# A change to a kernel

A Trainium2 kernel in Tile for eight cores. Each change is traced through the code before it is run; then its result is given, and at the end why.

## The inputs

From the reference program:

~~~python
D_MODEL = 1024
BATCH = 1
SEQ = 1024
DEPTH = 1
MIX_WIDTH = D_MODEL
POOL_WIDTH = D_MODEL // 4
POOL_WINDOWS = (2, 4, 8, 16)
POOL_GROUP = POOL_WIDTH // len(POOL_WINDOWS)
HEAD_DIM = 64
ATTN_WIDTH = MIX_WIDTH - POOL_WIDTH
N_HEADS = ATTN_WIDTH // HEAD_DIM
DILATED_CONFIGS = ((128, 1), (512, 4), (2048, 16))
BLOCK = 128
ROPE_THETA = 10000.0
IN_WIDTH = POOL_WIDTH + 3 * ATTN_WIDTH
_FF_RAW = -(-8 * D_MODEL // 3)
D_FF = ((_FF_RAW + 255) // 256) * 256
EPS = 1e-6
kernel_name = "hybrid_pool_dilated_attn_block"
_drawn_inputs = setup_float32
def setup_float32(seed: int = 0) -> dict:
    key = jax.random.key(0)
    ks = jax.random.split(key, 13)
    f32 = jnp.float32
    nrm = lambda k, shape, s: jax.random.normal(k, shape, f32) * s
    return {
        "x": jax.random.normal(ks[0], (BATCH, SEQ, D_MODEL), f32),
        "ln_pre_mix": 1.0 + nrm(ks[1], (DEPTH, D_MODEL), 0.05),
        "w_in": nrm(ks[2], (DEPTH, D_MODEL, IN_WIDTH), D_MODEL ** -0.5),
        "w_pool": nrm(ks[3], (DEPTH, len(POOL_WINDOWS), POOL_GROUP, POOL_GROUP), POOL_GROUP ** -0.5),
        "pool_scale": 1.0 + nrm(ks[4], (DEPTH, POOL_WIDTH), 0.1),
        "w_out": nrm(ks[5], (DEPTH, MIX_WIDTH, D_MODEL), MIX_WIDTH ** -0.5),
        "ln_post_mix": 1.0 + nrm(ks[6], (DEPTH, D_MODEL), 0.05),
        "ln_pre_ffn": 1.0 + nrm(ks[7], (DEPTH, D_MODEL), 0.05),
        "w_gate": nrm(ks[8], (DEPTH, D_MODEL, D_FF), D_MODEL ** -0.5),
        "w_up": nrm(ks[9], (DEPTH, D_MODEL, D_FF), D_MODEL ** -0.5),
        "w_down": nrm(ks[10], (DEPTH, D_FF, D_MODEL), D_FF ** -0.5),
        "ln_post_ffn": 1.0 + nrm(ks[11], (DEPTH, D_MODEL), 0.05),
    }
def setup_float32(seed=0):
    import zlib
    import numpy as np
    out = dict(_drawn_inputs(seed))
    spreads = {}
    factors = {}
    for name, (base, spread) in spreads.items():
        noise = np.random.default_rng([zlib.crc32(name.encode()), seed]).standard_normal(out[name].shape)
        drawn = base * np.exp(spread * noise) if base else spread * noise
        out[name] = __import__('jax').numpy.asarray(drawn.astype(out[name].dtype))
    for name, factor in factors.items():
        out[name] = (out[name] * factor).astype(out[name].dtype)
    return out
def setup_inputs():
    return {k: jnp.asarray(v).astype(jnp.bfloat16) for k, v in setup_float32(0).items()}
~~~

## The kernel

This version passes the check below.

~~~python
import math
import ml_dtypes
import numpy as np
import concourse.bass as bass
from concourse import mybir
from concourse.replica_groups import get_cc_xor_peer_info
BF = mybir.dt.bfloat16
F32 = mybir.dt.float32
ALU = mybir.AluOpType
ACT = mybir.ActivationFunctionType
NB = ml_dtypes.bfloat16
G8 = [list(range(8))]
NEG = -1.0e30
DFF = 2816
FC = DFF // 8
CT = (128, 128, 96)
PACE = 3
def input_shard_spec():
    a = ("core_a", "core_b", "hbm")
    return {
        "w_gate": (None, None, a),
        "w_up": (None, None, a),
        "w_pool": (None, ("core_a", "core_b"), None, None),
        "pool_scale": (None, ("core_a", "core_b")),
    }
def _count(d):
    c = ((d >= 0) & (d <= 128)).astype(np.int64)
    c += (d >= 0) & (d <= 512) & (d % 4 == 0)
    c += (d >= 0) & (d % 16 == 0)
    return c
def _log_factors():
    l2, l3 = 8 * math.log(2.0), 8 * math.log(3.0)
    best = None
    for i in range(128):
        a = 1.0 + i / 128.0
        b2 = float(np.float32(l2 / a).astype(NB))
        b3 = float(np.float32(l3 / a).astype(NB))
        e = max(abs(a * b2 - l2), abs(a * b3 - l3))
        if best is None or e < best[0]:
            best = (e, a, b2, b3)
    return best[1:]
def _tables():
    a, b2, b3 = _log_factors()
    val = np.array([NEG, 0.0, b2, b3])
    hard = np.array([NEG, 0.0, 0.0, 0.0])
    p = np.arange(128)
    eye = np.eye(128)
    common = {}
    common["ident"] = eye
    t64 = p % 64
    common["pair"] = (t64[:, None] == t64[None, :]) / 1024.0
    common["aid"] = a * eye
    common["nid"] = -eye
    common["pair4"] = (p[:, None] % 32 == p[None, :] % 32) / 1024.0
    m = np.arange(512)
    common["lba"] = val[_count(m[None, :] - p[:, None])]
    common["mba"] = hard[_count(p[:, None] + 384 - m[None, :])]
    common["mca"] = hard[_count(512 + 4 * (p[:, None] % 32 + 96 - np.arange(224)[None, :]))]
    def far(a):
        cnt = _count(512 + 4 * (a[None, :] - p[:, None]))
        return val[np.where((a[None, :] < 32) & (p[:, None] >= 96), 0, cnt)]
    common["lca"] = far(p)
    pos = np.arange(1024)
    freqs = 10000.0 ** (-np.arange(32) * (2.0 / 64))
    ang = pos[:, None] * freqs[None, :]
    cc = np.concatenate([np.cos(ang), np.cos(ang)], 1).reshape(8, 128, 64).transpose(1, 0, 2).reshape(128, 512)
    ss = np.concatenate([-np.sin(ang), np.sin(ang)], 1).reshape(8, 128, 64).transpose(1, 0, 2).reshape(128, 512)
    common["cc"] = cc
    common["ss"] = ss
    per = []
    for pid in range(8):
        g, b = pid // 2, pid % 2
        fp = np.arange(64)
        tl = 64 * (fp // 32) + 32 * b + fp % 32
        d = {}
        d["sel"] = (p[:, None] == tl[None, :]).astype(float)
        rel = np.arange(4)
        q = (128 * rel[:, None] + tl[None, :]).reshape(-1)
        qq = np.concatenate([256 + tl, 384 + tl])
        u = np.arange(64)
        au = 32 * (u // 16) + 16 * (u % 16 // 8) + 8 * b + u % 8
        win = (2, 4, 8, 16)[g]
        bc = ((p[:, None] <= tl[None, :]) & (p[:, None] > tl[None, :] - win)).astype(float)
        same = (p[:, None] == tl[None, :]).astype(float)
        d["bc0"] = bc / np.minimum(tl + 1, win)[None, :] - same
        d["bc"] = bc / win - same
        d["bp"] = ((p[:, None] - 128) > (tl[None, :] - win)).astype(float) / win
        d["mbb"] = hard[_count(qq[:, None] - m[None, :])]
        d["lbb"] = val[_count(q[None, :] - p[:, None])]
        d["mcb"] = hard[_count(512 + 4 * (au[p % 32][:, None] + 64 - np.arange(192)[None, :]))]
        d["lcb"] = far(au)
        per.append(d)
    def pack(d):
        off, o = {}, 0
        for k, v in d.items():
            off[k] = (o, v.shape[1])
            o += v.shape[1]
        return np.concatenate([v for v in d.values()], 1).astype(np.float32).astype(NB), off
    ca, coff = pack(common)
    pa = [pack(d) for d in per]
    return ca, coff, np.stack([x[0] for x in pa]), pa[0][1]
def kernel(tc, ins, outs):
    nc = tc.nc
    out = outs[0]
    cnp, coff, pnp, poff = _tables()
    ctab = nc.inline_tensor(cnp, name="ctab")
    ptab = nc.inline_tensor(pnp, name="ptab")
    x = ins["x"][0]
    ET = mybir.EngineType
    with (
        tc.manual_schedule(engines={ET.SP, ET.PE}),
        tc.sbuf_pool(name="const", bufs=1) as cp,
        tc.sbuf_pool(name="work", bufs=2) as wp,
        tc.sbuf_pool(name="pp", bufs=4) as ppool,
        tc.psum_pool(name="psw", bufs=5) as psw,
        tc.psum_pool(name="pst", bufs=1) as pst,
        tc.psum_pool(name="psv", bufs=2) as psv,
    ):
        def W(dt=F32, cols=512):
            return psw.tile([128, cols], dt, name="w", tag="w")
        def T(dt=F32, cols=512):
            return pst.tile([128, cols], dt, name="t", tag="t")
        ct = cp.tile([128, cnp.shape[1]], BF, name="ct")
        pt = cp.tile([128, pnp.shape[2]], BF, name="pt")
        def C(k):
            o, n = coff[k]
            return ct[:, o:o + n]
        def P(k):
            o, n = poff[k]
            return pt[:, o:o + n]
        w1 = cp.tile([128, 8, 448], BF, name="w1")
        g1 = cp.tile([128, 8], BF, name="g1")
        xo = cp.tile([128, 2, 512], BF, name="xo")
        gpm = cp.tile([128, 512], BF, name="gpm")
        gpf = cp.tile([128, 512], BF, name="gpf")
        gpf4 = cp.tile([128, 256], BF, name="gpf4")
        x24 = cp.tile([128, 2, 256], F32, name="x24")
        g2 = cp.tile([128, 8], BF, name="g2")
        wpool = cp.tile([64, 64], BF, name="wpool")
        psc = cp.tile([128, 1], BF, name="psc")
        psc32 = cp.tile([128, 1], F32, name="psc32")
        wo = cp.tile([128, 8, 1024], BF, name="wo")
        wgu = cp.tile([128, 8, 2 * FC], BF, name="wgu")
        wd = cp.tile([128, 8, 3, 1024], BF, name="wd")
        xt = cp.tile([128, 4, 1024], BF, name="xt")
        SYNC = mybir.DependencyInfo(mybir.DependencyClass.Sync, mybir.DependencyReason.SCHED_ONLY)
        paced = []
        def load(o, i, pace=PACE):
            d = nc.sync.dma_start(out=o, in_=i)
            if pace and len(paced) >= pace:
                tc.add_manual_dep(d.ins, paced[-pace].ins.name, SYNC, reason="pace")
            paced.append(d)
            return d
        def load_c(k0, k1, **kw):
            a, b = coff[k0][0], coff[k1][0] + coff[k1][1]
            load(ct[:, a:b], ctab[:, a:b], **kw)
        def load_x(t, eng=None):
            if eng is None:
                load(xt[:, t, :], x[128 * t:128 * t + 128, :], pace=False)
            else:
                eng.dma_start(out=xt[:, t, :], in_=x[128 * t:128 * t + 128, :])
        load_c("ident", "pair", pace=False)
        load_x(0, nc.scalar)
        nc.scalar.dma_start(out=g1[:], in_=ins["ln_pre_mix"][0].rearrange("(k p) -> p k", p=128))
        nc.scalar.preload_act_table_set("natural_log_exp_and_others")
        pid = nc.sync.partition_id()
        grp = pid // 2
        def load_p(k0, k1, **kw):
            a, b = poff[k0][0], poff[k1][0] + poff[k1][1]
            load(pt[:, a:b], ptab[bass.ds(pid, 1), :, a:b].rearrange("a p f -> (a p) f"), **kw)
        def load_w(slot, col):
            load(w1[:, :, slot * 64:(slot + 1) * 64],
                 ins["w_in"][0][:, bass.ds(col, 64)].rearrange("(k p) n -> p k n", p=128), pace=False)
        def load_xo(h):
            for n in range(2):
                load(xo[64 * n:64 * n + 64, h, :],
                     x[512 * h:512 * h + 512, n * 512:(n + 1) * 512][bass.ds(pid * 64, 64)], pace=False)
        load_w(0, pid * 64 + 256)
        load_w(1, pid * 64 + 1024)
        load_w(2, grp * 64 + 768)
        load_w(3, grp * 64 + 1536)
        load_x(1)
        load_xo(1)
        load_w(4, pid * 64 + 1792)
        load_w(5, grp * 64 + 2304)
        load_w(6, grp * 64)
        load_c("cc", "ss", pace=False)
        load_x(2)
        load_x(3)
        load_p("sel", "sel", pace=False)
        load_c("aid", "pair4", pace=False)
        load_c("mba", "mba", pace=False)
        load_p("bc0", "bp", pace=False)
        load_p("mbb", "mbb", pace=False)
        nc.scalar.dma_start(out=wpool[:], in_=ins["w_pool"][0, 0])
        nc.scalar.dma_start(out=psc[64:128, :], in_=ins["pool_scale"][0].rearrange("(p o) -> p o", o=1))
        load_c("lba", "lba", pace=False)
        load_p("lbb", "lbb", pace=False)
        load(g2[:], ins["ln_pre_ffn"][0].rearrange("(k p) -> p k", p=128), pace=False)
        load_c("mca", "lca", pace=False)
        load_p("mcb", "lcb", pace=False)
        load_xo(0)
        for n in range(2):
            load(gpm[64 * n:64 * n + 64, :], ins["ln_post_mix"][0:1, n * 512:(n + 1) * 512].broadcast_to([64, 512]))
        wout = ins["w_out"][0]
        for q in range(4):
            load(wo[0:64, 2 * q:2 * q + 2, :], wout[256 + 128 * q:384 + 128 * q, :].rearrange("(k p) n -> p k n", p=64))
        for q in range(2):
            load(wo[64:128, 2 * q:2 * q + 2, :], wout[768 + 128 * q:896 + 128 * q, :].rearrange("(k p) n -> p k n", p=64))
        for q in range(2):
            load(wo[64:128, 4 + 2 * q:6 + 2 * q, :], wout[128 * q:128 + 128 * q, :].rearrange("(k p) n -> p k n", p=64))
        for q in range(2):
            for nm, a, b, o in (("w_gate", 0, FC, 0), ("w_up", 0, FC - 32, FC + 32), ("w_up", FC - 32, FC, FC)):
                load(wgu[:, 4 * q:4 * q + 4, o:o + b - a], ins[nm][0][512 * q:512 * q + 512, a:b].rearrange("(k p) n -> p k n", p=128), pace=2)
        def load_wd(r0, r1, after=None):
            for r in range(r0, r1):
                base = ins["w_down"][0][r * FC:(r + 1) * FC, :]
                for c, m in enumerate(CT):
                    d = load(wd[0:m, r, c, :], base[c * 128:c * 128 + m, :], pace=2 if after is None else 3)
                    if after is not None and r == r0 and c == 0:
                        tc.add_manual_dep(d.ins, after.ins.name, SYNC, reason="load order")
        def load_gpf():
            for n in range(2):
                load(gpf[64 * n:64 * n + 64, :], ins["ln_post_ffn"][0:1, n * 512:(n + 1) * 512].broadcast_to([64, 512]))
            for n in range(4):
                load(gpf4[32 * n:32 * n + 32, :], ins["ln_post_ffn"][0:1, n * 256:(n + 1) * 256].broadcast_to([32, 256]))
        load_wd(0, 3)
        gm05 = cp.tile([128, 64], F32, name="gm05")
        nc.gpsimd.memset(gm05[:], -0.5)
        pairf = cp.tile([128, 128], F32, name="pairf")
        idf = cp.tile([128, 64], F32, name="idf")
        idp = cp.tile([128, 128], F32, name="idp")
        pair4f = cp.tile([128, 128], F32, name="pair4f")
        kq = cp.tile([65, 3, 1024], BF, name="kq")
        kqb = cp.tile([65, 512], BF, name="kqb")
        QA, KA, KB = 0, 1, 2
        vv = cp.tile([128, 8, 5, 64], BF, name="vv")
        nc.gpsimd.memset(kq[64:65, KA:KB + 1, :], 1.0)
        nc.gpsimd.memset(vv[:, :, 1, :], 1.0)
        vc = cp.tile([128, 4, 3, 64], BF, name="vc")
        nc.gpsimd.memset(vc[:, :, 1, :], 1.0)
        act = cp.tile([128, 2, 3, 512], BF, name="act")
        nc.gpsimd.memset(act[96:128, :, 2, :], 0.0)
        hT = [[cp.tile([128, 8, 256], BF, name=f"hT{h}{q}") for q in range(2)] for h in range(2)]
        KORD = (0, 1, 4, 5, 2, 3, 6, 7)
        def rpow(src, n=1):
            e = wp.tile([128, n], F32, name="re", tag=f"re{n}", bufs=4)
            r = wp.tile([128, n], F32, name="rr", tag=f"rr{n}", bufs=4)
            with tc.high_priority():
                nc.vector.tensor_scalar(out=e[:], in0=src, scalar1=1e-6, scalar2=None, op0=ALU.add)
                nc.gpsimd.tensor_tensor(out=r[:], in0=e[:], in1=gm05[:, 0:n], op=ALU.pow)
            return r
        sq = []
        def ssq(src):
            junk = wp.tile([128, 1024], BF, name="junkr", tag="junkr", bufs=1)
            s = wp.tile([128, 1], F32, name="rs", tag="rs", bufs=4)
            sq.append(nc.scalar.activation(out=junk[:, 0:src.shape[1]], in_=src, func=ACT.Square, accum_out=s[:]))
            return s
        warm = cp.tile([128, 512], BF, name="warm")
        nc.vector.memset(warm[:], 0.0)
        def warmup(n, ps=None):
            if ps is None:
                ps = W()
            for _ in range(n):
                nc.tensor.matmul(ps[:], warm[:, 0:128], warm[:], start=True, stop=True)
        rtok = cp.tile([128, 8], F32, name="rtok")
        xT = [hT[0][q][:].rearrange("p r f -> p (r f)").rearrange("p (k t) -> p k t", k=4) for q in range(2)]
        def hslice(h, k):
            return hT[h][k % 4 // 2][:].rearrange("p r (j n t) -> p r j n t", j=2, n=2)[:, :, k % 2, k // 4, :]
        def tnorm(t):
            s = ssq(xt[:, t, :])
            e = wp.tile([128, 1], F32, name="se", tag="se", bufs=4)
            nc.vector.tensor_scalar(out=e[:], in0=s[:], scalar1=1.0 / 1024.0, scalar2=1e-6, op0=ALU.mult, op1=ALU.add)
            nc.gpsimd.tensor_tensor(out=rtok[:, t:t + 1], in0=e[:], in1=gm05[:, 0:1], op=ALU.pow)
        def xpose(t):
            ps = W(BF, 1024)
            for k in range(8):
                nc.tensor.transpose(ps[:, k * 128:(k + 1) * 128], xt[:, t, k * 128:(k + 1) * 128], C("ident"))
            i = t % 4
            for q in range(2):
                nc.vector.tensor_mul(
                    out=xT[q][:, :, 128 * i:128 * i + 128],
                    in0=ps[:, 512 * q:512 * q + 512].rearrange("p (k t) -> p k t", k=4),
                    in1=g1[:, 4 * q:4 * q + 4].unsqueeze(2).broadcast_to([128, 4, 128]))
        qks = {}
        def pmm(ps, t, c0, c1):
            h, i = t // 4, t % 4
            for k in range(8) if h == 0 else KORD:
                f = dict(start=(k == 0), stop=(k == 7))
                if h == 0:
                    nc.tensor.matmul(ps[:, 0:c1 - c0], xT[k // 4][:, k % 4, 128 * i:128 * i + 128], w1[:, k, c0:c1], **f)
                else:
                    for r in range(2):
                        nc.tensor.matmul(ps[64 * r:64 * r + 64, 0:c1 - c0], hslice(1, k)[:, 2 * i + r, :], w1[:, k, c0:c1], **f)
        def pscale(t):
            return rtok[:, t:t + 1] if t < 4 else 1.0
        def projq(t):
            ps = W()
            pmm(ps, t, 0, 256)
            pr = wp.tile([128, 256], BF, name="pr", tag="pr")
            nc.scalar.activation(out=pr[:], in_=ps[:, 0:256], func=ACT.Copy, scale=pscale(t))
            t1 = wp.tile([128, 4, 64], BF, name="t1", tag="t1")
            t2 = wp.tile([128, 4, 64], BF, name="t2", tag="t2")
            qk = wp.tile([128, 4, 64], BF, name="qk", tag="qk", bufs=3)
            pr4 = pr[:].rearrange("p (h d) -> p h d", h=4)
            ccb = C("cc")[:, t * 64:(t + 1) * 64].unsqueeze(1).broadcast_to([128, 4, 64])
            nc.gpsimd.tensor_mul(out=t1[:], in0=pr4, in1=ccb)
            for hf in range(2):
                ssb = C("ss")[:, t * 64 + 32 * hf:t * 64 + 32 * hf + 32].unsqueeze(1).broadcast_to([128, 4, 32])
                nc.vector.tensor_mul(out=t2[:, :, 32 * hf:32 * hf + 32], in0=pr4[:, :, 32 - 32 * hf:64 - 32 * hf], in1=ssb)
            nc.vector.tensor_add(out=qk[:], in0=t1[:], in1=t2[:])
            qks[t] = qk
        def projv(t):
            ps = W()
            pmm(ps, t, 256, 448)
            nc.scalar.activation(out=vv[:, t, 0:5:2, :], in_=ps[:, 0:192].rearrange("p (a b) -> p a b", a=3),
                                 func=ACT.Copy, scale=pscale(t))
        pre = {}
        def pre1():
            ps = T()
            nc.tensor.matmul(ps[:, 0:1], pairf[:], pre["s"][:], start=True, stop=True)
            r = rpow(ps[:, 0:1])
            hb = wp.tile([128, 512], BF, name="xg", tag="xg")
            nc.vector.tensor_scalar(out=hb[:], in0=xo[:, 1, :], scalar1=r[:], scalar2=None, op0=ALU.mult)
            pre["hb"] = hb
        def pre2():
            ps = W(BF, 1024)
            for j in range(4):
                nc.tensor.transpose(ps[:, j * 128:(j + 1) * 128], pre["hb"][:, j * 128:(j + 1) * 128], C("ident"))
            for q in range(2):
                nc.vector.tensor_mul(
                    out=h2s[1][q][:].rearrange("p (j n t) -> p j n t", j=2, n=2),
                    in0=ps[:, 256 * q:256 * q + 256].rearrange("p (j n t) -> p j n t", j=2, n=2),
                    in1=g1[:].rearrange("p (n j) -> p j n", n=2)[:, 2 * q:2 * q + 2].unsqueeze(3).broadcast_to([128, 2, 2, 64]))
        def proj(t):
            projq(t)
            projv(t)
        def flip(t):
            qk = qks.pop(t)
            pq = W()
            for i, (hh, rhs, n) in enumerate(((0, C("ident"), 128), (1, C("ident"), 128), (3, C("ident"), 128), (2, P("sel"), 64))):
                nc.tensor.matmul(pq[0:64, i * 128:i * 128 + n], qk[:, hh, :], rhs, start=True, stop=True)
            nc.scalar.copy(out=kq[0:64, :, t * 128:(t + 1) * 128], in_=pq[0:64, 0:384].rearrange("p (a b) -> p a b", a=3))
            nc.scalar.copy(out=kqb[0:64, t * 64:(t + 1) * 64], in_=pq[0:64, 384:448])
        mxh = cp.tile([128, 16], BF, name="mxh")
        nats = {}
        def natmm(key, lhsT, kslot, k0, n):
            ps = W()
            nc.tensor.matmul(ps[:, 0:n], lhsT, kq[0:64, kslot, k0:k0 + n], start=True, stop=True)
            nats[key] = ps
        def nattr(key, bias, n, col):
            ps = nats.pop(key)
            jk = wp.tile([128, 512], BF, name="jk", tag="jk", bufs=1)
            nc.vector.tensor_tensor_reduce(
                out=jk[:, 0:n], in0=ps[:, 0:n], in1=bias, scale=1.0,
                scalar=accs.pop(key, NEG), op0=ALU.add, op1=ALU.max, accum_out=mxh[:, col:col + 1])
        def byclass(ap):
            return ap.rearrange("p (a c) -> p c a", c=4)
        def maxfar(lhsT, kslot, bias, acc):
            ps = W()
            for c in range(4):
                nc.tensor.matmul(ps[32 * c:32 * c + 32, 0:128], byclass(lhsT)[:, c], byclass(kq[0:64, kslot, 0:512])[:, c],
                                 start=True, stop=True, tile_position=(0, 32 * c))
            jk = wp.tile([128, 512], BF, name="jk", tag="jk", bufs=1)
            nc.vector.tensor_tensor_reduce(
                out=jk[:, 0:128], in0=ps[:, 0:128], in1=bias, scale=1.0,
                scalar=NEG, op0=ALU.add, op1=ALU.max, accum_out=acc)
        accs = {}
        farmax = cp.tile([128, 6], F32, name="farmax")
        farnat = cp.tile([128, 6], F32, name="farnat")
        SLOT = {("A", 4): 0, ("A", 5): 1, ("B", 2): 2, ("A", 6): 3, ("A", 7): 4, ("B", 3): 5}
        def fA(i):
            j = SLOT["A", i]
            maxfar(kq[0:64, QA, i * 128:(i + 1) * 128], KA, C("mca")[:, 96 - 32 * (i - 4):224 - 32 * (i - 4)], farmax[:, j:j + 1])
        def fB(u):
            j = SLOT["B", u]
            maxfar(kqb[0:64, u * 128:(u + 1) * 128], KB, P("mcb")[:, 64 - 64 * (u - 2):192 - 64 * (u - 2)], farmax[:, j:j + 1])
        def unclass(*keys):
            js = [SLOT[k] for k in keys]
            a, b = js[0], js[-1] + 1
            ps = T()
            nc.tensor.matmul(ps[:, 0:b - a], idp[:], farmax[:, a:b], start=True, stop=True)
            with tc.high_priority():
                nc.vector.tensor_copy(out=farnat[:, a:b], in_=ps[:, 0:b - a])
            for k, j in zip(keys, js):
                accs[k] = farnat[:, j:j + 1]
        def rangeA(i):
            k0 = 384 if i == 4 else 512 * (i // 4)
            return k0, 128 * (i + 1) - k0
        def rangeB(u):
            k0 = 384 if u == 2 else 512 * (u // 2)
            return k0, 256 * (u + 1) - k0
        def nA(i):
            k0, n = rangeA(i)
            natmm(("A", i), kq[0:64, QA, i * 128:(i + 1) * 128], KA, k0, n)
        def nB(u):
            k0, n = rangeB(u)
            natmm(("B", u), kqb[0:64, u * 128:(u + 1) * 128], KB, k0, n)
        def tA(i):
            n = rangeA(i)[1]
            nattr(("A", i), C("mba")[:, 512 - n:512], n, i)
        def tB(u):
            n = rangeB(u)[1]
            nattr(("B", u), P("mbb")[:, 512 - n:512], n, 8 + u)
        def mA(i):
            nA(i)
            tA(i)
        def mB(u):
            nB(u)
            tB(u)
        def vperm():
            ps = W()
            for c in range(4):
                for t in range(4):
                    nc.tensor.matmul(ps[32 * t:32 * t + 32, 128 * c:128 * c + 128], byclass(C("ident"))[:, c], vv[:, t, 0:3:2, :],
                                     start=True, stop=True, tile_position=(0, 32 * t))
            nc.scalar.copy(out=vc[:, :, 0:3:2, :], in_=ps[:].rearrange("p (c a d) -> p c a d", c=4, a=2))
        def rows(h):
            row = W()
            for i in range(4):
                nc.tensor.matmul(row[64:65, i * 128:(i + 1) * 128], mxh[:, 4 * h + i:4 * h + i + 1], C("nid"), start=True, stop=True)
            nc.scalar.copy(out=kq[64:65, QA, 512 * h:512 * h + 512], in_=row[64:65, :])
            row = W()
            for u in range(2):
                nc.tensor.matmul(row[64:65, u * 128:(u + 1) * 128], mxh[:, 8 + 2 * h + u:9 + 2 * h + u], C("nid"), start=True, stop=True)
            nc.vector.tensor_copy(out=kqb[64:65, 256 * h:256 * h + 256], in_=row[64:65, 0:256])
        class Attn:
            def __init__(self, h, send):
                self.h, self.send = h, send
                self.nj = 4 * h + 4
                self.oa = psv.tile([128, 512], F32, name="oa", tag="v")
                self.ob = psv.tile([128, 512], F32, name="ob", tag="v")
                self.p = {}
            def sfar(self):
                sa, sb = W(), W()
                nc.tensor.matmul(sa[:], C("aid"), C("lca").unsqueeze(1).broadcast_to([128, 4, 128]), start=True, stop=False)
                for c in range(4):
                    nc.tensor.matmul(sa[:, 128 * c:128 * c + 128], byclass(kq[:, KA, 0:512])[:, c], byclass(kq[:, QA, 512:1024])[:, c], start=False, stop=(c == 3))
                nc.tensor.matmul(sb[:, 0:256], C("aid"), P("lcb").unsqueeze(1).broadcast_to([128, 4, 64]), start=True, stop=False)
                for c in range(4):
                    nc.tensor.matmul(sb[:, 64 * c:64 * c + 64], byclass(kq[:, KB, 0:512])[:, c], byclass(kqb[:, 256:512])[:, c], start=False, stop=(c == 3))
                pa = ppool.tile([128, 768], BF, name="pa", tag="pa")
                nc.scalar.activation(out=pa[:, 0:512], in_=sa[:], func=ACT.Exp, scale=0.125)
                nc.scalar.activation(out=pa[:, 512:768], in_=sb[:, 0:256], func=ACT.Exp, scale=0.125)
                self.p["far"] = pa
            def vfar(self):
                pa = self.p.pop("far")
                for c in range(4):
                    nc.tensor.matmul(byclass(self.oa[:])[:, c], vc[:, c, 0:2, :], pa[:, 128 * c:128 * c + 128], start=(c == 0), stop=False)
                for c in range(4):
                    nc.tensor.matmul(byclass(self.ob[:, 0:256])[:, c], vc[:, c, 1:3, :], pa[:, 512 + 64 * c:576 + 64 * c], start=(c == 0), stop=False)
            def s(self, j):
                h = self.h
                lo = 128 * max(0, j - 4 * h)
                hi = 128 if j < 4 * h else 512
                na, m0 = hi - lo, max(0, 512 * h - 128 * j)
                nb, lb, mb0 = na // 2, lo // 2, m0 // 2
                one = na + nb <= 512
                sa = W()
                sb = sa[:, na:na + nb] if one else W()[:, 0:nb]
                nc.tensor.matmul(sa[:, 0:na], C("aid"), C("lba")[:, m0:m0 + na], start=True, stop=False)
                nc.tensor.matmul(sa[:, 0:na], kq[:, KA, j * 128:(j + 1) * 128], kq[:, QA, 512 * h + lo:512 * h + hi], start=False, stop=True)
                nc.tensor.matmul(sb, C("aid"), P("lbb")[:, mb0:mb0 + nb], start=True, stop=False)
                nc.tensor.matmul(sb, kq[:, KB, j * 128:(j + 1) * 128], kqb[:, 256 * h + lb:256 * h + lb + nb], start=False, stop=True)
                pa = ppool.tile([128, 768], BF, name="pa", tag="pa")
                nc.scalar.activation(out=pa[:, 0:na + nb if one else na], in_=sa[:, 0:na + nb if one else na], func=ACT.Exp, scale=0.125)
                if not one:
                    nc.scalar.activation(out=pa[:, na:na + nb], in_=sb, func=ACT.Exp, scale=0.125)
                self.p[j] = (pa, lo, na)
            def v(self, j):
                pa, lo, na = self.p.pop(j)
                a, b = j == 0, j == self.nj - 1
                nb, lb = na // 2, lo // 2
                nc.tensor.matmul(self.oa[:, lo:lo + na], vv[:, j, 0:2, :], pa[:, 0:na], start=a, stop=b)
                nc.tensor.matmul(self.ob[:, lb:lb + nb], vv[:, j, 1:3, :], pa[:, na:na + nb], start=a, stop=b)
            def fin(self):
                sA, sB, _ = self.send
                oa, ob = self.oa, self.ob
                rd = wp.tile([128, 512], F32, name="rd", tag="rd")
                with tc.high_priority():
                    nc.scalar.activation(out=rd[64:128, :], in_=oa[64:128, :], func=ACT.Ln)
                    first = nc.scalar.activation(out=rd[64:128, :], in_=rd[64:128, :], func=ACT.Exp, scale=-1.0)
                    nc.vector.tensor_mul(out=sA[0:64].rearrange("p s t -> p (s t)"), in0=oa[0:64, :], in1=rd[64:128, :])
                second = nc.scalar.activation(out=rd[0:64, 0:256], in_=ob[0:64, 0:256], func=ACT.Ln)
                tc.add_manual_dep(second.ins, first.ins.name, NOSYNC, reason="engine order")
                nc.scalar.activation(out=rd[0:64, 0:256], in_=rd[0:64, 0:256], func=ACT.Exp, scale=-1.0)
                nc.vector.tensor_mul(out=sB[64:128].rearrange("p s t -> p (s t)"), in0=ob[64:128, 0:256], in1=rd[0:64, 0:256])
        pool_d = {}
        def pool_a(h):
            ps = W()
            for i in range(4):
                t = 4 * h + i
                nc.tensor.matmul(ps[0:64, i * 64:(i + 1) * 64], vv[:, t, 4, :], P("bc0") if t == 0 else P("bc"), start=True, stop=(t == 0))
                if t > 0:
                    nc.tensor.matmul(ps[0:64, i * 64:(i + 1) * 64], vv[:, t - 1, 4, :], P("bp"), start=False, stop=True)
            dt = wp.tile([64, 256], BF, name="dt", tag="dt")
            nc.scalar.copy(out=dt[:], in_=ps[0:64, 0:256])
            pool_d[h] = dt
        def pool_b(h):
            py = W()
            nc.tensor.matmul(py[64:128, 0:256], wpool[:], pool_d[h][:], start=True, stop=True)
            nc.scalar.activation(out=sends[h][2][64:128].rearrange("p s t -> p (s t)"), in_=py[64:128, 0:256],
                                 func=ACT.Copy, scale=psc32[64:128, :])
        sends = [(cp.tile([128, 8, 64], BF, name=f"sA{h}"), cp.tile([128, 8, 32], BF, name=f"sB{h}"),
                  cp.tile([128, 8, 32], BF, name=f"sC{h}")) for h in range(2)]
        LA = [cp.tile([128, 8, 64], BF, name=f"LA{h}") for h in range(2)]
        x2s = [cp.tile([128, 512], F32, name=f"x2{h}") for h in range(2)]
        h2s = [[cp.tile([128, 256], BF, name=f"h2{h}{q}") for q in range(2)] for h in range(2)]
        rc2 = [cp.tile([128, 8, 3, 64], BF, name=f"rc2{h}") for h in range(2)]
        yos = [cp.tile([128, 512], BF, name=f"yo{h}") for h in range(2)]
        NOSYNC = mybir.DependencyInfo(mybir.DependencyClass.NoSync, mybir.DependencyReason.DATA)
        sent = []
        def send(cc, *args, **kw):
            inc = cc.remote_dma_broadcast_einops(*args, **kw)
            t = cc.last_trigger
            if sent:
                tc.add_manual_dep(t.ins, sent[-1].ins.name, NOSYNC, reason="send order")
            sent.append(t)
            return inc
        def exch1(h):
            sA, sB, sC = sends[h]
            L = LA[h]
            lv = L[64:128].rearrange("p (x g) (m f) -> p x (g m) f", x=2, m=2)
            with tc.collective(replica_groups=G8, shared_outs=[L[:]], sems=1, stream="mix") as cc:
                inc = send(cc, lv[:, 1], sC[64:128], remote_sem=cc.sems[0], rearrange="R p S f -> S p R f")
                inc += send(cc, L[0:64], sA[0:64], remote_sem=cc.sems[0], rearrange="R p S f -> S p R f")
                inc += send(cc, lv[:, 0], sB[64:128], remote_sem=cc.sems[0], rearrange="R p S f -> S p R f")
                cc.wait_inc(cc.sems[0], inc, acquire=[L[:]])
        class Post:
            def __init__(self, h):
                self.h = h
            def mm(self, k0=0, k1=8):
                L = LA[self.h]
                if k0 == 0:
                    self.ps = psv.tile([128, 512], F32, name="pm", tag="v")
                ps = self.ps
                for k in range(k0, k1):
                    for n in range(2):
                        nc.tensor.matmul(ps[64 * n:64 * n + 64, :], L[:, k, :], wo[:, k, n * 512:(n + 1) * 512], start=(k == 0), stop=(k == 7))
                if k1 < 8:
                    return
                with tc.high_priority():
                    self.s = ssq(ps[:])
                self.gp = wp.tile([128, 512], F32, name="gp", tag="gp")
                nc.vector.tensor_mul(out=self.gp[:], in0=ps[:], in1=gpm[:])
            def n1(self):
                ps = T()
                nc.tensor.matmul(ps[:, 0:1], pairf[:], self.s[:], start=True, stop=True)
                r = rpow(ps[:, 0:1])
                x2 = x2s[self.h]
                with tc.high_priority():
                  nc.vector.scalar_tensor_tensor(out=x2[:], in0=self.gp[:], scalar=r[:], in1=xo[:, self.h, :], op0=ALU.mult, op1=ALU.add)
                with tc.high_priority():
                    self.s2 = ssq(x2[:])
                if self.h == 1:
                    order["act"] = sq[-1]
                self.xb = wp.tile([128, 512], BF, name="xb", tag="xg")
                with tc.high_priority():
                    nc.gpsimd.tensor_copy(out=self.xb[:], in_=x2[:])
            def n2(self):
                ps = T()
                nc.tensor.matmul(ps[:, 0:1], pairf[:], self.s2[:], start=True, stop=True)
                r2 = rpow(ps[:, 0:1])
                self.dg = wp.tile([128, 128], BF, name="dg", tag="dg")
                with tc.high_priority():
                    nc.vector.tensor_scalar(out=self.dg[:], in0=C("ident"), scalar1=r2[:], scalar2=None, op0=ALU.mult)
            def n3(self):
                pt2 = W()
                for j in range(4):
                    nc.tensor.matmul(pt2[:, j * 128:(j + 1) * 128], self.xb[:, j * 128:(j + 1) * 128], self.dg[:], start=True, stop=True)
                with tc.high_priority():
                    for q in range(2):
                        self.last = nc.vector.tensor_mul(
                            out=h2s[self.h][q][:].rearrange("p (j n t) -> p j n t", j=2, n=2),
                            in0=pt2[:, 256 * q:256 * q + 256].rearrange("p (j n t) -> p j n t", j=2, n=2),
                            in1=g2[:].rearrange("p (n j) -> p j n", n=2)[:, 2 * q:2 * q + 2].unsqueeze(3).broadcast_to([128, 2, 2, 64]))
                if self.h == 1:
                    order["dve"] = self.last
        def exch2(h):
            with tc.collective(replica_groups=G8, shared_outs=[hT[h][0][:], hT[h][1][:]], sems=2, stream="ag") as cc:
                for q in range(2):
                    inc = send(cc, hT[h][q][:], h2s[h][q][:], remote_sem=cc.sems[q], repeat="R p f -> S p R f")
                    cc.wait_inc(cc.sems[q], inc, acquire=[hT[h][q][:]])
        order = {}
        def ordered(eng, d):
            if eng in order:
                tc.add_manual_dep(d.ins, order.pop(eng).ins.name, NOSYNC, reason="engine order")
        class FF:
            def __init__(self, h):
                self.h = h
                self.steps = self.run()
            def go(self, n=999):
                for _ in range(n):
                    if next(self.steps, None) is None:
                        return
            def run(self):
                h, open_ = self.h, {}
                for kind, c, k0, k1 in (("g", 0, 0, 4), ("u", 0, 0, 4), ("g", 0, 4, 8), ("u", 0, 4, 8), ("g", 1, 0, 8), ("u", 1, 0, 8), ("g", 2, 0, 8), ("u", 2, 0, 8)):
                    m = CT[c]
                    if k0 == 0:
                        open_[kind] = W()
                    ps = open_[kind]
                    o = 128 * c if kind == "g" else FC + 32 + 128 * c
                    for k in KORD[k0:k1]:
                        f = dict(start=(k == 0), stop=(k == 7))
                        if kind == "u" and c == 2:
                            for r in range(2):
                                nc.tensor.matmul(ps[64 * r:64 * r + 64, 0:256], wgu[:, k, 2 * FC - 64:2 * FC], hslice(h, k)[:, 4 * r:4 * r + 4, :], **f)
                        else:
                            nc.tensor.matmul(ps[:], wgu[:, k, o:o + 128], hslice(h, k), **f)
                        if k == 7:
                            if kind == "g":
                                sg = wp.tile([128, 512], BF, name="sg", tag="sg")
                                ordered("act", nc.scalar.activation(out=sg[0:m, :], in_=ps[0:m, :], func=ACT.Silu))
                                if c == 2:
                                    nc.vector.tensor_mul(out=act[64:96, h, c, :], in0=ps[96:128, :], in1=sg[64:96, :])
                            elif c < 2:
                                ordered("dve", nc.vector.tensor_mul(out=act[:, h, c, :], in0=ps[:], in1=sg[:]))
                            else:
                                for r in range(2):
                                    nc.vector.tensor_mul(out=act[0:64, h, c, 256 * r:256 * r + 256], in0=ps[64 * r:64 * r + 64, 0:256], in1=sg[0:64, 256 * r:256 * r + 256])
                        yield 1
        def exch3(h):
            with tc.collective(replica_groups=G8, shared_outs=[rc2[h][:]], sems=1, stream="act") as cc:
                inc = send(cc,
                    rc2[h][:], act[:, h].rearrange("p c (s t) -> p c s t", t=64), remote_sem=cc.sems[0], rearrange="R p c S t -> S p R c t")
                cc.wait_inc(cc.sems[0], inc, acquire=[rc2[h][:]])
        class Down:
            def __init__(self, h):
                self.h = h
            def mm(self, r0=0, r1=8):
                h = self.h
                if r0 == 0:
                    self.ps = W()
                ps = self.ps
                for r in range(r0, r1):
                    for c, m in enumerate(CT):
                        for n in range(2):
                            nc.tensor.matmul(ps[64 * n:64 * n + 64, :], rc2[h][0:m, r, c, :], wd[0:m, r, c, n * 512:(n + 1) * 512],
                                             start=(r == 0 and c == 0), stop=(r == 7 and c == 2))
                if r1 < 8:
                    return
                self.s = ssq(ps[:])
                self.gp = wp.tile([128, 512], F32, name="gp", tag="gp")
                nc.vector.tensor_mul(out=self.gp[:], in0=ps[:], in1=gpf[:])
            def n1(self):
                ps = T()
                nc.tensor.matmul(ps[:, 0:1], pairf[:], self.s[:], start=True, stop=True)
                r = rpow(ps[:, 0:1])
                nc.vector.scalar_tensor_tensor(out=yos[self.h][:], in0=self.gp[:], scalar=r[:], in1=x2s[self.h][:], op0=ALU.mult, op1=ALU.add)
        def exch4(h):
            gat = hT[h]
            allgather(gat[:], yos[h][:])
            ov = out[0, 512 * h:512 * h + 512, :].rearrange("(r t) (n f) -> t r n f", t=64, n=2)
            for n in range(2):
                nc.sync.dma_start(out=ov[:, :, n, :], in_=gat[64 * n:64 * n + 64])
        def spread():
            for sc in range(2):
                for n in range(4):
                    p0 = 64 * (n // 2) + 32 * sc
                    nc.sync.dma_start(out=x24[32 * n:32 * n + 32, sc, :], in_=x2s[1][p0:p0 + 32, 256 * (n % 2):256 * (n % 2) + 256])
        class Tail:
            def __init__(self, sc):
                self.sc = sc
            def mm(self, r0=0, r1=8):
                sc = self.sc
                if r0 == 0:
                    self.ps = W()
                ps = self.ps
                for r in range(r0, r1):
                    for c, m in enumerate(CT):
                        for n in range(4):
                            nc.tensor.matmul(ps[32 * n:32 * n + 32, 0:256], rc2[1][0:m, r, c, 32 * sc:32 * sc + 32], wd[0:m, r, c, n * 256:(n + 1) * 256],
                                             start=(r == 0 and c == 0), stop=(r == 7 and c == 2), tile_position=(0, 32 * n))
                if r1 < 8:
                    return
                self.s = ssq(ps[:, 0:256])
                self.gp = wp.tile([128, 512], F32, name="gp", tag="gp")
                nc.vector.tensor_mul(out=self.gp[:, 0:256], in0=ps[:, 0:256], in1=gpf4[:])
            def n1(self):
                sc = self.sc
                ps = T()
                nc.tensor.matmul(ps[:, 0:1], pair4f[:], self.s[:], start=True, stop=True)
                r = rpow(ps[:, 0:1])
                nc.vector.scalar_tensor_tensor(out=yos[1][:, 256 * sc:256 * sc + 256], in0=self.gp[:, 0:256], scalar=r[:], in1=x24[:, sc, :], op0=ALU.mult, op1=ALU.add)
        gats = [xt[:].rearrange("p a b -> p (a b)").rearrange("p (r f) -> p r f", r=8), hT[1][0][:], hT[1][1][:]]
        def last_send(cc, i):
            dst, src = gats[i], (yos[0][:] if i == 0 else yos[1][:, 256 * i - 256:256 * i])
            for arm in tc.SwitchCoreId([ET.Pool]):
                base, rank = arm.logical - arm.logical % 8, arm.logical % 8
                to = get_cc_xor_peer_info(arm.logical, rank, node_id_4=arm.node_id_4)
                cc.remote_dma(dst[:, rank, :], src, remote_sem=cc.sems[i], pid=to.peer_pid,
                              routing_id=to.peer_routing_id, dma_engine_mask=to.peer_dma_mask)
                if rank == 0:
                    inc = sum(bin(get_cc_xor_peer_info(base + r, r, node_id_4=arm.node_id_4).peer_dma_mask).count("1") for r in range(8))
                    cc.wait_inc(cc.sems[i], inc, acquire=[dst])
            return i, 0, dst
        def last_store(cc, sent):
            i, inc, dst = sent
            if i == 0:
                ov = out[0, 0:512, :].rearrange("(r t) (n f) -> t r n f", t=64, n=2)
                for n in range(2):
                    for q in range(2):
                        nc.sync.dma_start(out=ov[:, 4 * q:4 * q + 4, n, :], in_=dst[64 * n:64 * n + 64, 4 * q:4 * q + 4])
            else:
                ov = out[0, 512:1024, :].rearrange("(r u t) (n f) -> u n t r f", u=2, t=32, n=4)
                for n in range(4):
                    (nc.sync if n % 2 == 0 or i == 1 else nc.scalar).dma_start(out=ov[i - 1, n], in_=dst[32 * n:32 * n + 32])
        warmup(7)
        xpose(0)
        tnorm(0)
        nc.vector.tensor_copy(out=pairf[:], in_=C("pair"))
        nc.vector.tensor_copy(out=idf[:], in_=C("ident")[:, 0:64])
        warmup(5)
        projq(0)
        xpose(1)
        tnorm(1)
        pre["s"] = ssq(xo[:, 1, :])
        projq(1)
        pre1()
        projv(0)
        projv(1)
        pre2()
        exch2(1)
        xpose(2)
        nc.vector.tensor_copy(out=pair4f[:], in_=C("pair4"))
        nc.gpsimd.tensor_copy(out=idp[:].rearrange("p (a c) -> p a c", c=4), in_=C("ident").rearrange("p (c a) -> p a c", c=4))
        flip(0)
        tnorm(2)
        xpose(3)
        proj(2)
        flip(1)
        tnorm(3)
        mA(0)
        proj(3)
        nc.vector.tensor_copy(out=psc32[64:128, :], in_=psc[64:128, :])
        flip(2)
        mA(1)
        mB(0)
        flip(3)
        mA(2)
        mA(3)
        mB(1)
        projq(4)
        pool_a(0)
        projv(4)
        rows(0)
        pool_b(0)
        projq(5)
        a0 = Attn(0, sends[0])
        a0.s(0)
        a0.s(1)
        flip(4)
        a0.s(2)
        a0.v(0)
        a0.s(3)
        a0.v(1)
        flip(5)
        projv(5)
        fA(4)
        a0.v(2)
        a0.v(3)
        a0.fin()
        exch1(0)
        projq(6)
        fA(5)
        projq(7)
        unclass(("A", 4))
        mA(4)
        fB(2)
        projv(6)
        spare = psv.tile([128, 512], F32, name="oa", tag="v")
        flip(6)
        warmup(2, spare)
        unclass(("A", 5), ("B", 2))
        mA(5)
        vperm()
        flip(7)
        mB(2)
        fA(6)
        p0, p1 = Post(0), Post(1)
        p0.mm(0, 2)
        fA(7)
        fB(3)
        warmup(1, spare)
        unclass(("A", 6))
        mA(6)
        p0.mm(2, 4)
        unclass(("A", 7), ("B", 3))
        nA(7)
        nB(3)
        tA(7)
        tB(3)
        p0.mm(4, 8)
        projv(7)
        rows(1)
        p0.n1()
        pool_a(1)
        a1 = Attn(1, sends[1])
        a1.sfar()
        a1.s(3)
        a1.s(4)
        p0.n2()
        a1.vfar()
        a1.s(5)
        p0.n3()
        exch2(0)
        a1.v(3)
        a1.v(4)
        pool_b(1)
        load_wd(3, 8, p0.last)
        load_gpf()
        for j in range(6, 8):
            a1.s(j)
            a1.v(j - 1)
        a1.v(7)
        a1.fin()
        exch1(1)
        f0, f1 = FF(0), FF(1)
        f0.go(15)
        p1.mm()
        f0.go(3)
        p1.n1()
        f0.go(11)
        p1.n2()
        f0.go(5)
        p1.n3()
        exch2(1)
        f0.go()
        exch3(0)
        f1.go()
        exch3(1)
        spread()
        d0 = Down(0)
        t0, t1_ = Tail(0), Tail(1)
        with tc.collective(replica_groups=G8, shared_outs=gats, sems=3) as cc:
            d0.mm()
            t0.mm(0, 2)
            d0.n1()
            sent0 = last_send(cc, 0)
            t0.mm(2, 8)
            t1_.mm(0, 3)
            last_store(cc, sent0)
            t0.n1()
            sent1 = last_send(cc, 1)
            t1_.mm(3, 8)
            t1_.n1()
            last_store(cc, sent1)
            sent2 = last_send(cc, 2)
            last_store(cc, sent2)
~~~

## The check

Each version is built for the chip and then run in the instruction-level simulator with its race detector on. The run must end, and the outputs must be finite and agree with the reference within bounds. A version can fail by a data race, a semaphore race, a deadlock, NaN or inf, wrong values, a read of memory that it has not written, or a refusal by the build. The simulator fills memory that was never written with NaN and refuses most reads of bytes that still belong to an earlier tile. Tile gives a tile its slot at its first write; tiles of one tag take their slots in the order in which the code first writes them, while other ready work may be reordered; a deadlock over slots is found when the kernel is built.

## Change 1, to the kernel above

~~~diff
--- before.py
+++ after.py
@@ -136,6 +136,7 @@
         gpf4 = cp.tile([128, 256], BF, name="gpf4")
         x24 = cp.tile([128, 2, 256], F32, name="x24")
         g2 = cp.tile([128, 8], BF, name="g2")
+        grow = cp.tile([16, 128], BF, name="grow")
         wpool = cp.tile([64, 64], BF, name="wpool")
         psc = cp.tile([128, 1], BF, name="psc")
         psc32 = cp.tile([128, 1], F32, name="psc32")
@@ -161,7 +162,10 @@
                 eng.dma_start(out=xt[:, t, :], in_=x[128 * t:128 * t + 128, :])
         load_c("ident", "pair", pace=False)
         load_x(0, nc.scalar)
-        nc.scalar.dma_start(out=g1[:], in_=ins["ln_pre_mix"][0].rearrange("(k p) -> p k", p=128))
+        nc.scalar.dma_start(out=grow[0:8, :], in_=ins["ln_pre_mix"][0].rearrange("(k p) -> k p", p=128))
+        load_x(1, nc.scalar)
+        load_x(2, nc.scalar)
+        nc.scalar.dma_start(out=grow[8:16, :], in_=ins["ln_pre_ffn"][0].rearrange("(k p) -> k p", p=128))
         nc.scalar.preload_act_table_set("natural_log_exp_and_others")
         pid = nc.sync.partition_id()
         grp = pid // 2
@@ -179,13 +183,11 @@
         load_w(1, pid * 64 + 1024)
         load_w(2, grp * 64 + 768)
         load_w(3, grp * 64 + 1536)
-        load_x(1)
         load_xo(1)
         load_w(4, pid * 64 + 1792)
         load_w(5, grp * 64 + 2304)
         load_w(6, grp * 64)
         load_c("cc", "ss", pace=False)
-        load_x(2)
         load_x(3)
         load_p("sel", "sel", pace=False)
         load_c("aid", "pair4", pace=False)
@@ -196,7 +198,6 @@
         nc.scalar.dma_start(out=psc[64:128, :], in_=ins["pool_scale"][0].rearrange("(p o) -> p o", o=1))
         load_c("lba", "lba", pace=False)
         load_p("lbb", "lbb", pace=False)
-        load(g2[:], ins["ln_pre_ffn"][0].rearrange("(k p) -> p k", p=128), pace=False)
         load_c("mca", "lca", pace=False)
         load_p("mcb", "lcb", pace=False)
         load_xo(0)
@@ -267,11 +268,20 @@
         xT = [hT[0][q][:].rearrange("p r f -> p (r f)").rearrange("p (k t) -> p k t", k=4) for q in range(2)]
         def hslice(h, k):
             return hT[h][k % 4 // 2][:].rearrange("p r (j n t) -> p r j n t", j=2, n=2)[:, :, k % 2, k // 4, :]
+        def gcol(i, g):
+            ps = T(BF, 1024)
+            nc.tensor.transpose(ps[:, 0:8], grow[0:8, :], C("ident")[0:8, 0:8]) if i == 0 else nc.tensor.transpose(ps[:, 0:16], grow[:], C("ident")[0:16, 0:16])
+            nc.vector.tensor_copy(out=g[:], in_=ps[:, 8 * i:8 * i + 8])
+        def after_send(d):
+            if sent:
+                tc.add_manual_dep(d.ins, sent[-1].ins.name, NOSYNC, reason="engine order")
         def tnorm(t):
             s = ssq(xt[:, t, :])
             e = wp.tile([128, 1], F32, name="se", tag="se", bufs=4)
             nc.vector.tensor_scalar(out=e[:], in0=s[:], scalar1=1.0 / 1024.0, scalar2=1e-6, op0=ALU.mult, op1=ALU.add)
-            nc.gpsimd.tensor_tensor(out=rtok[:, t:t + 1], in0=e[:], in1=gm05[:, 0:1], op=ALU.pow)
+            d = nc.gpsimd.tensor_tensor(out=rtok[:, t:t + 1], in0=e[:], in1=gm05[:, 0:1], op=ALU.pow)
+            if t == 3:
+                after_send(d)
         def xpose(t):
             ps = W(BF, 1024)
             for k in range(8):
@@ -304,7 +314,9 @@
             qk = wp.tile([128, 4, 64], BF, name="qk", tag="qk", bufs=3)
             pr4 = pr[:].rearrange("p (h d) -> p h d", h=4)
             ccb = C("cc")[:, t * 64:(t + 1) * 64].unsqueeze(1).broadcast_to([128, 4, 64])
-            nc.gpsimd.tensor_mul(out=t1[:], in0=pr4, in1=ccb)
+            d = nc.gpsimd.tensor_mul(out=t1[:], in0=pr4, in1=ccb)
+            if t == 3:
+                after_send(d)
             for hf in range(2):
                 ssb = C("ss")[:, t * 64 + 32 * hf:t * 64 + 32 * hf + 32].unsqueeze(1).broadcast_to([128, 4, 32])
                 nc.vector.tensor_mul(out=t2[:, :, 32 * hf:32 * hf + 32], in0=pr4[:, :, 32 - 32 * hf:64 - 32 * hf], in1=ssb)
@@ -706,44 +718,47 @@
                 ov = out[0, 512:1024, :].rearrange("(r u t) (n f) -> u n t r f", u=2, t=32, n=4)
                 for n in range(4):
                     (nc.sync if n % 2 == 0 or i == 1 else nc.scalar).dma_start(out=ov[i - 1, n], in_=dst[32 * n:32 * n + 32])
-        warmup(7)
+        warmup(6)
+        gcol(0, g1)
         xpose(0)
         tnorm(0)
         nc.vector.tensor_copy(out=pairf[:], in_=C("pair"))
         nc.vector.tensor_copy(out=idf[:], in_=C("ident")[:, 0:64])
-        warmup(5)
-        projq(0)
         xpose(1)
         tnorm(1)
+        xpose(2)
+        gcol(1, g2)
+        tnorm(2)
+        warmup(6)
+        projq(0)
+        projq(1)
         pre["s"] = ssq(xo[:, 1, :])
-        projq(1)
+        projq(2)
         pre1()
         projv(0)
         projv(1)
+        projv(2)
         pre2()
         exch2(1)
-        xpose(2)
         nc.vector.tensor_copy(out=pair4f[:], in_=C("pair4"))
         nc.gpsimd.tensor_copy(out=idp[:].rearrange("p (a c) -> p a c", c=4), in_=C("ident").rearrange("p (c a) -> p a c", c=4))
         flip(0)
-        tnorm(2)
         xpose(3)
-        proj(2)
+        tnorm(3)
         flip(1)
-        tnorm(3)
         mA(0)
+        flip(2)
         proj(3)
         nc.vector.tensor_copy(out=psc32[64:128, :], in_=psc[64:128, :])
-        flip(2)
         mA(1)
         mB(0)
+        mA(2)
         flip(3)
-        mA(2)
+        projq(4)
         mA(3)
         mB(1)
-        projq(4)
+        projv(4)
         pool_a(0)
-        projv(4)
         rows(0)
         pool_b(0)
         projq(5)
~~~

### Trace

1. Hunks in order.
   - New `grow` [16,128] BF, one buffer in `cp`, 256 bytes per partition.
   - The strided `g1` load becomes a row load into `grow[0:8]`; x tiles 1 and 2 and `grow[8:16]` go on the scalar queue.
   - `load_x(1)`, `load_x(2)` and the strided `g2` load leave the sync queue.
   - New `gcol` (tag "t" PSUM, one slot) and `after_send` (NoSync edge to `sent[-1]`).
   - `tnorm(3)`'s pow and `projq(3)`'s `t1` multiply get that edge.
   - The main sequence is reordered through `pool_b(0)`; tags "w", "t", "qk", "pr", "rs" are affected.

2. Does `grow` hold the right numbers? `"(k p) -> k p"` with p=128 puts element 128k+p at row k, column p. The transpose gives column k, partition p, which is what `"(k p) -> p k"` gave. `gcol(0, g1)` transposes rows 0..7 to `ps[:, 0:8]` and copies columns 0:8. `gcol(1, g2)` transposes all 16 rows to `ps[:, 0:16]` and copies columns 8:16, rows 8..15, which are `ln_pre_ffn`. The values match.

3. Operand legality of the transposes. Input [8,128] with identity [8,8] gives K=8 and output [128,8]; the second is K=16, output [128,16]. All SBUF operands start at partition 0. The output tile is `T(BF, 1024)`, 2048 bytes, one bank, the same dtype as the input. By the Trainium skill's PSUM page, a 2-byte transpose writes pairs into whole 4-byte words. Counts 8 and 16 are even, the step is one and the start is aligned, so every element lands in place. The vector copy reads bf16 PSUM at byte 16 and writes SBUF, which is allowed.

4. Is any byte read before it is written? `gcol(0)` reads `grow[0:8]` and the corner of `ident`, both loaded by DMAs traced earlier. `gcol(1)` reads 16 rows, all filled by two DMAs. `g1` is first read in `xpose(0)`, after `gcol(0)`; `g2` first in `n3`, far after `gcol(1)`. Tile tracks these as RAW dependencies, so DMA queue order is not relied on.

5. x tiles. `xt[:, 1]` and `xt[:, 2]` now come through the scalar queue. Each has a single writer and its readers (`xpose`, `ssq`) follow in trace order, so the semaphores come from Tile. The later use of `xt` as `gats[0]` comes long after.

6. Pacing. `load` appends to `paced` even with `pace=False`. The first paced load is `gpm`, after `load_p("mcb")` and two `load_xo(0)` entries, so `paced[-3]` is still the `mcb` load. Dropping three earlier entries shifts nothing.

7. The one "t" slot: `gcol(0)`, `gcol(1)`, `pre1`, later `unclass`. Each earlier tile is released by a vector copy, or in `pre1` by the `rpow` add. `pre1`'s matmul follows `gcol(1)` on PE, and `gcol(1)`'s copy needs only its own transpose. No loop here.

8. The five "w" slots. Order: warmup, xpose 0, 1, 2, warmup, projq 0, 1, 2, projv 0, 1, 2, pre2. Tile 6 (`projq(0)`) takes the first warmup's slot, which needs no reader. Tile 7 needs xpose 0's multiplies; tile 8, xpose 1's. Tile 11 (`projv(2)`) needs `projq(0)`'s copy, which needs `rtok` column 0 from `tnorm(0)`. Tile 12 (`pre2`) needs `projq(1)`'s copy. None depends on a later PE instruction.

9. Does tag "qk" with three buffers lock up? `projq(0..2)` fill three before any flip. The fourth, in `proj(3)`, wants slot 0, freed by `flip(0)`, which is earlier on PE. The fifth, `projq(4)`, wants slot 1, freed by `flip(1)`. `pr` has two buffers: `projq(2)` waits for `projq(0)`'s pr readers, `t1` and `t2`, which depend on the "cc"/"ss" loads alone. These run free.

10. "rs" has four: `tnorm` 0, 1, 2, then `pre["s"]`; `tnorm(3)` takes slot 0, released by the vector add in `tnorm(0)`. "se" has four and only four `tnorm` calls. `junkr` has one buffer, used by successive activations on ScalarE. Also closed.

11. `after_send`: could the edge form a cycle? It fires only at t=3, after `exch2(1)` has appended to `sent`; `NOSYNC` and `sent` are assigned before either call. The trigger needs `h2s[1]`, from `pre2`, `hb`, `pre1` and `pre["s"]`. None of these reads `rtok` column 3 or `t1` of t=3, and the PE instructions before `pre2` need only tiles 0..2. `hT[1]` has no earlier accessor. On every core the send precedes anything that needs column 3, so no core waits on a peer in a ring.

12. Is the edge legal between these instructions? The same `add_manual_dep(..., NOSYNC, ...)` form joins triggers in `send`. It adds order only; no data rests on it, since all data dependencies are tracked separately. The trigger's engine is not printed; a Pool trigger fits the "engine order" wording.

13. The reordered maxima. `mA(0)` needs keys 0..127, after `flip(0)`. `mA(1)` needs 0..255 and `mB(0)` keys 0..255 with `kqb[0:128]`: flips 0 and 1 are done. `mA(2)` has k0=0, n=384 and query block 2: flips 0..2 precede it, and `flip(3)` is not needed. `mA(3)`, n=512, and `mB(1)`, `kqb[128:256]`, follow `flip(3)`. `rows(0)` reads `mxh` columns 0..3 and 8..9, all written.

14. `projq(4)` now precedes `mA(3)`. It reads `hslice(1, ...)`, so PE waits there for the gather of `exch2(1)`. That send was issued after `pre2` and needs nothing from `mA(3)`. `pool_a(0)` reads `vv` for t=0..3, written by `projv(0..3)`; the move past `projv(4)` is harmless.

15. `xT` aliases `hT[0]`: tiles 0..3 occupy disjoint columns, `xpose(3)` precedes `proj(3)`, and `exch2(0)` rewrites `hT[0]` much later, with the peers' writes acquired through the collective.

16. Weighing: no fault was found. The riskiest new access is the 16-row transpose of `grow`, closed by the two row DMAs and by `ps[:, 8 * i:8 * i + 8]`. The next risk is the NoSync edge on Pool, closed by `pre2` not needing tile 3. The version is expected to pass, the remaining doubt lying in builder handling of that edge.

Verdict before the run: it passes the check (chance of passing: 88 in 100).

### Result

The version passed the check.

## Why change 1 passed

A near version read memory that it had not written, or went out of bounds:

~~~text
concourse.bass_interp.WorkerFailure: Worker process crashed during simulation: 1 (exit code 1), 2 (exit code 1), 3 (exit code 1), 4 (exit code 1), 5 (exit code 1), 6 (exit code 1), 7 (exit code 1), 8 (exit code 1)
Worker 1 raised RuntimeError: Attempt to read data for sbuf tensor g1_117 (id: 9) accessed memory that's uninitialized
(The other workers' errors are in this exception's `raised`, and on stderr.)
~~~

From that version to this one:

~~~diff
--- before.py
+++ after.py
@@ -720,6 +720,6 @@
                     (nc.sync if n % 2 == 0 or i == 1 else nc.scalar).dma_start(out=ov[i - 1, n], in_=dst[32 * n:32 * n + 32])
         warmup(6)
+        gcol(0, g1)
         xpose(0)
-        gcol(0, g1)
         tnorm(0)
         nc.vector.tensor_copy(out=pairf[:], in_=C("pair"))
~~~

The place most easily broken is the first read of `g1`. It is no longer filled by a DMA at the head of the kernel, but by the vector copy in `gcol`, `nc.vector.tensor_copy(out=g[:], in_=ps[:, 8 * i:8 * i + 8])`. The multiplies in `xpose(0)` take `in1=g1[:, 4 * q:4 * q + 4]...`, so the copy must stand before them in the code. In this version `gcol(0, g1)` stands directly before `xpose(0)`.

The near version differs only in calling `xpose(0)` first. The multiplies were then recorded while `g1` had no writer, so no read-after-write dependency arose. The later copy could only be made to wait for the read. The message, "sbuf tensor g1_117 ... accessed memory that's uninitialized", fits this. It names the tensor but not the reader; the only reads of `g1` that stand before the copy in the near version are the multiplies in `xpose(0)`.

The deciding rule is that dependencies follow the order in which the code makes its accesses: a read is ordered only behind writes already recorded. That is how Tile tracks accesses, and the message agrees with it. `gcol(0, g1)` in turn has its sources recorded: the `grow[0:8, :]` DMA and the "ident" load both precede it. No run on the chip is shown.

The trace in hindsight. The forecast was right. Step 4 decided it: "`g1` is first read in `xpose(0)`, after `gcol(0)`", which is the order the near version reverses.

Step 9 is false in "which depend on the "cc"/"ss" loads alone": both products also read `pr4`, copied with `scale=pscale(t)`, so for `projq(0)` they need `rtok` column 0 as well. That is written by `tnorm(0)`, ahead of them, so the conclusion stands.

Step 12 rested on a guess, since the trigger's engine is not printed. The pass settles that the builder accepts this NoSync edge and that no slot cycle arises.

To carry over. When a tile once filled by an early DMA is filled instead by a computed copy, check that the call making the copy stands in the code before the first call that reads the tile, because a read made first gets no dependency on it.
